# A change to a kernel

A Trainium2 kernel in Tile. Each change is traced through the code before it is run; then its result is given, and at the end why.

## The inputs

From the reference program:

~~~python
D_MODEL = 1024
BATCH = 1
SEQ = 1024
DEPTH = 1
N_MIXERS = 4
EPS = 1e-6
POOL_WINDOWS = (2, 4, 8, 16)
POOL_GROUP = D_MODEL // len(POOL_WINDOWS)
S5_GROUP = 16
S5_GROUPS = D_MODEL // S5_GROUP
S5_STATE = 64
S5_DT_MIN = 1e-3
S5_DT_MAX = 1e-1
LRU_WIDTH = D_MODEL
LRU_BLOCKS = 4
LRU_BLOCK = LRU_WIDTH // LRU_BLOCKS
LRU_CONV = 4
LRU_C = 8.0
SB_HEADS = 16
SB_HEAD_DIM = D_MODEL // SB_HEADS
SB_Q_BLOCK = 128
FFN_HIDDEN = 2816
FFN_CONV = 3
kernel_name = "interleaved_pool_s5_rglru_stickbreak_trunk"
~~~

The reference program's inputs, by name, type and shape:

~~~text
x: float32 [1, 1024, 1024]
norm_mix_g: float32 [1, 1024]
norm_ffn_g: float32 [1, 1024]
pool_w: float32 [1, 4, 256, 256]
pool_b: float32 [1, 1024]
pool_scale: float32 [1, 1024]
s5_lam_re: float32 [0, 64, 64]
s5_lam_im: float32 [0, 64, 64]
s5_log_dt: float32 [0, 64]
s5_b_re: float32 [0, 64, 64, 16]
s5_b_im: float32 [0, 64, 64, 16]
s5_c_re: float32 [0, 64, 16, 64]
s5_c_im: float32 [0, 64, 16, 64]
s5_d: float32 [0, 1024]
s5_w_out: float32 [0, 1024, 2048]
s5_b_out: float32 [0, 2048]
lru_w_in: float32 [0, 1024, 2048]
lru_conv_w: float32 [0, 4, 1024]
lru_conv_b: float32 [0, 1024]
lru_w_a: float32 [0, 4, 256, 256]
lru_b_a: float32 [0, 1024]
lru_w_x: float32 [0, 4, 256, 256]
lru_b_x: float32 [0, 1024]
lru_lam: float32 [0, 1024]
lru_w_out: float32 [0, 1024, 1024]
sb_w_qkv: float32 [0, 1024, 3072]
sb_q_g: float32 [0, 64]
sb_k_g: float32 [0, 64]
sb_w_o: float32 [0, 1024, 1024]
ffn_w_in: float32 [1, 1024, 5632]
ffn_conv_w: float32 [1, 3, 5632]
ffn_conv_b: float32 [1, 5632]
ffn_w_out: float32 [1, 2816, 1024]
~~~

## The kernel

This version passes the check below.

~~~python
from contextlib import ExitStack, nullcontext
import concourse.bass as bass
import concourse.tile as tile
from concourse import mybir
from concourse._compat import with_exitstack
F32 = mybir.dt.float32
F32R = mybir.dt.float32r
BF16 = mybir.dt.bfloat16
AF = mybir.ActivationFunctionType
ALU = mybir.AluOpType
PSUM = bass.MemoryType.PSUM
P = 128
S = 1024
D = 1024
F = 2816
NS = S // P
NK = D // P
NF = F // P
NG = 4
GRP = D // NG
WINDOWS = (2, 4, 8, 16)
HALO = 16
EPS = 1e-6
FOLD = 2 * D**0.5
CW, CB, GM = 0, 3 * 2 * NF, 4 * 2 * NF
GF = GM + NK
NPAR = GF + NK
WIDE = P + HALO
SHORT = P + HALO // 2
NSHORT = 2 * NG - 2
FAC = NG * WIDE // 2
ID = FAC + 2 * NG * HALO
BD = ID + P
NOPS_A = 3
XBUFS = 5
BY_DMA = 4
PAD = 24
NH = 512
HALVES = [slice(0, NH), slice(NH, D)]
NP2 = NF // 2
def woven(t):
    return t.rearrange("p (a b) -> p b a", a=2)
def apart(bank):
    return bank.rearrange("p (b a) -> p a b", a=2)
def halved(t, n=2):
    return t.rearrange("p (a b) -> p a b", a=n)
@with_exitstack
def trunk_kernel(ctx: ExitStack, tc: tile.TileContext, x, consts, par, rows, pool_w, w_in, w_out, out):
    nc = tc.nc
    const = ctx.enter_context(tc.tile_pool(name="const", bufs=1))
    dram = ctx.enter_context(tc.tile_pool(name="dram", bufs=1, space=bass.MemoryType.DRAM))
    ps_x = ctx.enter_context(tc.tile_pool(name="ps_x", bufs=2, space=PSUM))
    nop_a = ctx.enter_context(tc.tile_pool(name="nop_a", bufs=1))
    hls = ctx.enter_context(tc.tile_pool(name="hls", bufs=1))
    work = ctx.enter_context(tc.tile_pool(name="work", bufs=1, side="right"))
    mid = ExitStack()
    n2_pool = mid.enter_context(tc.tile_pool(name="n2_pool", bufs=1, side="right"))
    pre = ExitStack()
    pp = pre.enter_context(tc.tile_pool(name="pre", bufs=1))
    ps_p = pre.enter_context(tc.tile_pool(name="ps_p", bufs=3, space=PSUM))
    def bank2(name):
        return ps_p.tile([P, 2 * NH], F32, tag="ps", name=name)
    def raw_tile(name):
        return work.tile([P, 2, D], F32, tag="raw", name=name, bufs=2)
    def hl_tile(name):
        return hls.tile([P, 2, NH], F32R, tag="hl", name=name, bufs=7)
    def split(src, name, log=None):
        t = hl_tile(name)
        nc.scalar.activation(t[:, 0, :], src, AF.Copy)
        m = nc.vector.tensor_tensor(t[:, 1, :], src, t[:, 0, :].bitcast(F32), ALU.subtract)
        if log is not None:
            log.append(m.ins)
        return t
    xs = {}
    def load_x(j):
        if j < 2 or j >= 2 + XBUFS:
            xs[j] = hls.tile([P, D], F32, tag="hl", name=f"x{j}", bufs=7)
        else:
            xs[j] = pp.tile([P, D], F32, tag="x", name=f"x{j}", bufs=XBUFS)
        for cols in HALVES if j == 0 else [slice(0, D)]:
            nc.sync.dma_start(xs[j][:, cols], x[j * P : (j + 1) * P, cols])
    cst = pp.tile([P, BD], F32, tag="cst", name="cst")
    band = pp.tile([P, NG, WIDE], F32, tag="band", name="band")
    def affine(t, src, op, fill, base, pattern, step):
        nc.gpsimd.affine_select(out=t, in_=src, compare_op=op, fill=fill, base=base, pattern=pattern, channel_multiplier=step)
    rows_raw = raw_tile("rows_raw")
    scale = rows_raw[:, 0, :GRP]
    gain8 = rows_raw[:NK, 1, 2 * P : 3 * P]
    rows8, bias8 = (rows_raw[:NK, 1, i * NH : i * NH + 2 * P].rearrange("k (r p) -> k r p", p=P) for i in range(2))
    bias8 = bias8.bitcast(F32R)
    idle = work.tile([P, NH], BF16, tag="sum", name="idle", bufs=3)
    nc.gpsimd.memset(idle, 0.0)
    nc.vector.memset(scale, 0.0)
    eps_t = const.tile([P, 1], F32, tag="eps", name="eps_t")
    nc.vector.memset(eps_t, D * EPS)
    warm = pp.tile([P, 1], F32, tag="warm", name="warm")
    with tc.issue_after(nc.scalar.dma_start(scale[:NG, :], rows[0].rearrange("(g d) -> g d", d=GRP)).ins):
        nc.scalar.activation(warm, eps_t, AF.Sqrt)
    nc.gpsimd.dma_start(rows8, rows.rearrange("r (k p) -> k r p", p=P))
    pick = pp.tile([P, NG], F32, tag="pick", name="pick")
    nc.gpsimd.memset(pick, 0.0)
    affine(pick, pick, ALU.not_equal, 1.0, 0, [[1, NG]], -1)
    bias_hl = pp.tile([P, D], F32R, tag="bias_hl", name="bias_hl")
    nc.gpsimd.memset(bias_hl.bitcast(F32), 0.0)
    for g, w in enumerate(WINDOWS):
        m = band[:, g, :]
        nc.gpsimd.memset(m, FOLD / w)
        affine(m, m, ALU.is_ge, 0.0, 0, [[1, WIDE]], -1)
        affine(m, m, ALU.is_gt, 0.0, w, [[-1, WIDE]], 1)
        affine(m, m, ALU.not_equal, FOLD / w - FOLD, 0, [[1, WIDE]], -1)
    par_sb = const.tile([P, NPAR + PAD], F32, tag="par", name="par_sb")
    wp_raw = raw_tile("wp_raw").rearrange("p a (c d) -> p (a c) d", d=GRP)
    idle_ps = bank2("idle_ps")[:, :NH]
    def keep_warm(n):
        for _ in range(n):
            nc.tensor.matmul(idle_ps, idle[:, :P], idle, start=True, stop=True)
    keep_warm(7)
    load_x(0)
    nc.sync.dma_start(cst[:, :ID], consts[:, :ID])
    load_x(1)
    nc.sync.dma_start(par_sb[:, GM:NPAR], par[:, GM:])
    nc.sync.dma_start(cst[:, ID:], consts[:, ID:])
    for g in range(0, NG, 2):
        nc.sync.dma_start(wp_raw[:, 2 * g : 2 * g + 4, :], pool_w[g : g + 2].rearrange("g (k p) d -> p (g k) d", p=P))
    load_x(2)
    band0 = cst[:, :FAC].bitcast(BF16).rearrange("p (g s) -> p g s", s=WIDE)
    fac = cst[:, FAC:ID].rearrange("p (c t) -> p c t", t=HALO)
    ident = cst[:, ID:]
    marks = {}
    def rstd_of(src, name, halves=False):
        junk = pp.tile([P, D], BF16, tag="junk", name=f"junk_{name}")
        st = pp.tile([P, 8], F32, tag="st", name=f"st_{name}", bufs=8)
        part, first, ms, root, q, inv, half = (st[:, i : i + 1] for i in range(7))
        bias = eps_t
        if halves:
            bias = first
            nc.scalar.activation(junk[:, :NH], src[:, :NH], AF.Square, accum_out=half)
            nc.vector.tensor_scalar(first, half, D * EPS, None, op0=ALU.add)
            src, junk = src[:, NH:], junk[:, NH:]
        nc.scalar.activation(junk, src, AF.Square, accum_out=part)
        marks[name] = nc.scalar.activation(root, part, AF.Sqrt, bias=bias).ins
        nc.vector.tensor_scalar(ms, part, first if halves else D * EPS, None, op0=ALU.add)
        nc.vector.scalar_tensor_tensor(q, root, root, ms, op0=ALU.mult, op1=ALU.add)
        nc.vector.reciprocal(inv, q)
        return root, inv
    def normed(out, src, r):
        return nc.vector.tensor_scalar(out, src, r[0], r[1], op0=ALU.mult, op1=ALU.mult).ins
    bands, stats = {}, {}
    def mixer_norm(j):
        t = bands[j] = pp.tile([P, NG, WIDE], F32, tag="bandr", name=f"bandr{j}", bufs=2)
        for groups in [slice(0, 2), slice(2, 4)] if j == 0 else [slice(0, NG)]:
            marks[f"band{j}"] = normed(t[:, groups, :], (band if j else band0)[:, groups, :], stats[j])
    def slots(name):
        ps, last = bank2(name), ps_x.tile([P, NH], F32, tag="X", name=f"{name}x")
        return [
            halved(ps)[:, :, : NSHORT // 2 * SHORT].rearrange("p b (c t) -> p b c t", t=SHORT),
            last[:, : 2 * WIDE].rearrange("p (c t) -> p c t", t=WIDE),
        ]
    def parted(t, n):
        return t[:, :NSHORT, :n].rearrange("p (b c) t -> p b c t", b=2), t[:, NSHORT:, : min(2 * n, t.shape[2])]
    def windows(ps, src, weights, n):
        for c in range(NK):
            b, i = divmod(c, NSHORT // 2)
            o, cols = (ps[0][:, b, i], min(n, SHORT)) if c < NSHORT else (ps[1][:, c - NSHORT], n)
            m = nc.tensor.matmul(o[:, :cols], src[:, c * P : (c + 1) * P], weights[:, c // 2, :cols], start=True, stop=True)
        return m.ins
    ones = pp.tile([P, P], F32R, tag="ones", name="ones")
    nc.vector.memset(ones.bitcast(F32), 1.0)
    wps = pp.tile([P, 2 * NG, GRP], F32, tag="wps", name="wps")
    def scale_rows():
        ps = bank2("ps_scale")
        rows_b = [ps[:, g * GRP : (g + 1) * GRP] for g in range(NG)]
        for g in range(NG):
            marks["scale"] = nc.tensor.matmul(rows_b[g], pick[:, g : g + 1].to_broadcast([P, P]), scale, start=True, stop=True).ins
        return rows_b
    def mixer_weights(scale_b, chunks):
        for c in chunks:
            marks["wps"] = nc.vector.scalar_tensor_tensor(
                wps[:, c, :], scale_b[c // 2], par_sb[:, GM + c : GM + c + 1], wp_raw[:, c, :], op0=ALU.mult, op1=ALU.mult
            ).ins
    b8 = rows8[:, 1, :]
    bias_row = dram.tile([1, D], F32, tag="bias_row", name="bias_row")
    biased = {}
    def bias_spread():
        biased["tile"] = work.tile([P, D], F32, tag="ha", name="bias_b", bufs=1)
        nc.sync.dma_start(biased["tile"], bias_row.to_broadcast([P, D]))
    def bias_into(j):
        if j >= BY_DMA:
            biased[j] = nc.gpsimd.dma_start(xs[j], biased["tile"], accum_op=ALU.add).ins
    def pool_bias():
        marks["bias"] = nc.scalar.activation(bias8[:, 0, :], b8, AF.Copy).ins
        marks["bias_dve"] = nc.vector.tensor_tensor(bias8[:, 1, :], b8, bias8[:, 0, :].bitcast(F32), ALU.subtract).ins
        nc.gpsimd.dma_start(bias_row.rearrange("o (k p) -> (o k) p", p=P), b8)
        for l in range(2):
            m = nc.sync.dma_start(bias_hl[l : l + 1, :].bitcast(F32), bias8[:, l, :].bitcast(F32)).ins
        with tc.issue_after(m):
            for j in range(3, NS):
                load_x(j)
                if j == 4:
                    bias_spread()
            marks["loads"] = nc.sync.dma_start(par_sb[:, :GM], par[:, :GM]).ins
    def gain_rows():
        ps = ps_x.tile([P, NH], F32, tag="X", name="ps_gain")[:NK, :P]
        marks["gain_pe"] = nc.tensor.matmul(ps, par_sb[:, GF : GF + NK], ident, start=True, stop=True).ins
        marks["gain"] = nc.scalar.activation(
            gain8.rearrange("k (s a) -> k a s", a=2), ps.rearrange("k (a s) -> k a s", a=2), AF.Copy, scale=FOLD
        ).ins
        gain_row = dram.tile([1, D], F32, tag="gain_row", name="gain_row")
        nc.gpsimd.dma_start(gain_row.rearrange("o (k p) -> (o k) p", p=P), gain8)
        gain_b = pp.tile([P, D], F32, tag="gain_b", name="gain_b")
        marks["gain_load"] = nc.gpsimd.dma_start(gain_b, gain_row.to_broadcast([P, D])).ins
        return gain_b
    ds, gains = {}, []
    def mixer_window(j, ps=None):
        ps = slots(f"psd{j}") if ps is None else ps
        n = WIDE if j < NS - 1 else P
        marks[f"psd{j}"] = windows(ps, xs[j], bands.pop(j), n)
        dh = ds[j] = pp.tile([P, NK, WIDE], F32, tag="dh", name=f"dh{j}", bufs=2)
        if j == 0:
            more, op = fac, ALU.mult
        else:
            more, op = ds["halo"], ALU.add
        for o, m in zip(ps, parted(more, HALO if j == 0 else HALO // 2)):
            o = o[..., : m.shape[-1]]
            marks["first"] = nc.vector.tensor_tensor(o, o, m, op).ins
        for o, i in zip(parted(dh, min(n, SHORT)), ps):
            k = min(n, i.shape[-1])
            marks[f"dh{j}"] = nc.scalar.activation(o[..., :k], i[..., :k], AF.Copy).ins
        ds["halo"] = dh[:, :, P:]
    n2s = {}
    x1_dram = dram.tile([S, D], F32, tag="x1_dram", name="x1_dram")
    def mixer_out(j, stats=True):
        dh = ds.pop(j)
        ps = bank2(f"psy{j}")
        for c in range(NK):
            o = ps[:, c // 2 * GRP : (c // 2 + 1) * GRP]
            m = nc.tensor.matmul(
                o, dh[:, c, :P], wps[:, c, :], start=c % 4 == 0, stop=j >= BY_DMA and c % 4 == 3, skip_group_check=True
            )
        for h in range(0 if j >= BY_DMA else 2):
            cols = slice(h * NH, (h + 1) * NH)
            m = nc.tensor.matmul(ps[:, cols], ones, bias_hl[:, cols], start=False, stop=True, skip_group_check=True)
        marks[f"psy{j}"] = m.ins
        x1 = n2s[j] = xs.pop(j)
        marks[j] = nc.vector.tensor_tensor(x1, ps, x1, ALU.add).ins
        marks[f"x1_{j}"] = nc.sync.dma_start(x1_dram[j * P : (j + 1) * P, :], x1).ins
        if stats:
            mixer_out_stats(j)
    def mixer_out_stats(j):
        n2s[j] = (n2s[j], rstd_of(n2s[j], f"b{j}"))
    def ffn_norm(j):
        x1, r = n2s[j]
        n2 = n2s[j] = pp.tile([P, D], F32, tag="n2", name=f"n2_{j}", bufs=2)
        nc.vector.tensor_tensor(r[1], r[0], r[1], ALU.mult)
        marks[f"n{j}"] = nc.vector.scalar_tensor_tensor(n2, x1, r[1], gains[0], op0=ALU.mult, op1=ALU.mult).ins
    n2f = n2_pool.tile([P, NK, S], F32, tag="n2f", name="n2f")
    nops = {}
    def nop_tile(pool, name):
        return pool.tile([P, 2, 4, NH], F32R, tag="nop", name=name, bufs=NOPS_A if pool is nop_a else 7 - NOPS_A)
    for b in ("B11", "T1", "B21"):
        nops[b] = nop_tile(nop_a, b)
    def ffn_operand(j):
        n2 = n2s.pop(j)
        ps = bank2(f"pst{j}")
        for c in range(NK):
            nc.tensor.transpose(ps[:, c * P : (c + 1) * P], n2[:, c * P : (c + 1) * P], ident)
        ps3 = ps.rearrange("p (c a s) -> p c a s", c=NK, a=2)
        lo, hi = slice(0, 4), slice(4, 8)
        half, q = divmod(j, NS // 2)
        cols = slice(q * P // 2, (q + 1) * P // 2)
        here, first = (n2f[:, :, h * NH : (h + 1) * NH].rearrange("p c (a s) -> p c a s", a=2)[:, :, :, cols] for h in (half, 0))
        if half == 0:
            split_n(nops["B11"], ps3[:, lo], cols)
            split_n(nops["B21"], ps3[:, hi], cols)
            nc.scalar.activation(here, ps3, AF.Copy)
            return
        b11, b12, b22 = first[:, lo], ps3[:, lo], here[:, hi]
        nc.scalar.activation(b22, ps3[:, hi], AF.Copy)
        sub(b11, b11, b12)
        marks["T1"] = split_n(nops["T1"], b11, cols)
        sub(here[:, lo], b22, b12)
    def split_n(t, src, cols=None, ks=slice(None)):
        h, l = (t[:, i, ks] if cols is None else t[:, i].rearrange("p k (a s) -> p k a s", a=2)[:, :, :, cols] for i in range(2))
        hi = nc.scalar.activation(h, src, AF.Copy).ins
        return hi, nc.vector.tensor_tensor(l, src, h.bitcast(F32), ALU.subtract).ins
    order = [j + k * NP2 for j in range(NP2) for k in range(2)]
    raws, sums, aops = {}, {}, {}
    def load_in(n):
        raws[n] = raw_tile(f"win{n}")
        nc.sync.dma_start(raws[n], w_in[order[n]])
    def sub(out, a, b):
        nc.vector.tensor_tensor(out, a, b, ALU.subtract)
    def add(out, a, b):
        nc.vector.tensor_tensor(out, a, b, ALU.add)
    def tmp(name):
        return work.tile([P, NH], F32, tag="sum", name=name, bufs=3)
    def sums_in(n, *names):
        def more(out, a):
            nc.gpsimd.dma_start(out, a, accum_op=ALU.add)
        a11, a12, a21, a22 = (raws[n][:, i, k * NH : (k + 1) * NH] for i in range(2) for k in range(2))
        for name in names:
            if name == "load":
                s3 = sums[n, "S3"] = tmp(f"S3_{n}")
                with tc.issue_after(marks["loads" if n < 2 else f"x1_{NS - 1}"]):
                    nc.sync.dma_start(s3, w_in[order[n]][:, 0, :NH])
            elif name == "S3":
                more(sums[n, "S3"], a21)
            elif name == "S1":
                more(a21, a22)
            elif name == "S2":
                sums[n, "S2"] = a11
                more(a11, a21)
            else:
                sums[n, "S4"] = a12
                more(a12, a11)
    def prep_in(n, op):
        a11, a12, a21, a22 = (raws[n][:, i, k * NH : (k + 1) * NH] for i in range(2) for k in range(2))
        if op in ("S1", "S2") and (n, "S3") not in sums:
            s3 = sums[n, "S3"] = tmp(f"S3_{n}")
            add(s3, a11, a21)
            add(a21, a21, a22)
        if op in ("S2", "S4") and (n, "S2") not in sums:
            sums[n, "S2"] = a11
            add(a11, a21, a11)
        if op == "S4" and (n, "S4") not in sums:
            add(a12, a12, a11)
        if op == "S3":
            src = sums[n, "S3"]
        else:
            src = {"A11": a11, "A12": a12, "S1": a21, "A22": a22, "S2": a11, "S4": a12}[op]
        log = []
        aops[n, op] = split(src, f"{op}s_{n}", log)
        marks[op, n] = log[0]
        if op == "A22" and n + 2 < NF:
            load_in(n + 2)
            sums_in(n + 2, "load", "S3", "S1")
    def product(bank, a, b, opens):
        m = 0
        for k in range(4):
            ks = slice(k * P, (k + 1) * P)
            for i, l in ((0, 0), (0, 1), (1, 0)):
                nc.tensor.matmul(bank, a[:, i, ks], woven(b[:, l, k, :]), start=opens and m == 0, stop=m == 11, skip_group_check=not opens)
                m += 1
    STEPS = {
        "P1": ("A11", "B11", "X"), "P6": ("S2", "T2", "Y"), "P5": ("S1", "T1", "Z"), "P2": ("A12", "B21", "X"),
        "P7": ("S3", "T3", "Y"), "P3": ("S4", "B22", "Z"), "P4": ("A22", "T4", "Y"),
    }
    banks, hid = {}, {}
    def small(tag, name, bufs):
        return work.tile([P, NH], F32, tag=tag, name=name, bufs=bufs)
    def multiply(n, p):
        a, b, z = STEPS[p]
        opens = p in ("P1", "P6", "P5")
        if opens:
            pool = ps_x if z == "X" else ps_yz
            banks[n, z] = pool.tile([P, NH], F32, tag=z, name=f"{z}{n}")
        product(banks[n, z], aops.pop((n, a)), nops[b], opens)
    def step(n, p):
        a, b, z = STEPS[p]
        if (n, a) in aops:
            multiply(n, p)
        bank = banks[n, z]
        tt = nc.vector.tensor_tensor
        if p == "P1":
            hid[n, "q1"] = small("q1", f"q1_{n}", 2)
            nc.scalar.activation(hid[n, "q1"], bank, AF.Copy, scale=-1.0)
        elif p == "P2":
            hid[n, "a"] = work.tile([P, S], F32, tag="ha", name=f"ha{n}", bufs=1)
            nc.scalar.activation(hid[n, "a"][:, :NH], bank, AF.Copy)
        elif p == "P6":
            hid[n, "q2"] = tmp(f"q2_{n}") if n < 2 else late.tile([P, NH], F32, tag="q2", name=f"q2_{n}", bufs=2)
            marks[f"q2_{n}"] = tt(hid[n, "q2"], bank, hid[n, "q1"], ALU.subtract).ins
        elif p == "P5":
            hid[n, "r"] = left.tile([P, NH], F32, tag="r", name=f"r_{n}", bufs=2)
            tt(hid[n, "r"], hid[n, "q1"], bank, ALU.subtract)
        elif p == "P7":
            hid[n, "b"] = late.tile([P, S], F32, tag="hb", name=f"hb{n}", bufs=1)
            m = tt(hid[n, "b"][:, NH:], hid[n, "r"], bank, ALU.subtract).ins
            if n < 2:
                with tc.issue_after(m):
                    tt(hid[n, "a"][:, NH:], banks[n, "Z"], hid[n, "q2"], ALU.add)
                    for k in ((10, 11), (14,))[n]:
                        prep_event(k + LOOK)
        elif p == "P3":
            if n >= 2:
                tt(hid[n, "a"][:, NH:], bank, hid[n, "q2"], ALU.add)
        else:
            tt(hid[n, "b"][:, :NH], hid[n, "q1"], bank, ALU.subtract)
    def conv(src, f, kind):
        t = late.tile([P, S], F32, tag=kind, name=f"{kind}{f}", bufs=2)
        w = [par_sb[:, CW + 3 * f + i : CW + 3 * f + i + 1] for i in range(3)]
        nc.scalar.activation(t, src, AF.Identity, bias=par_sb[:, CB + f : CB + f + 1], scale=w[2])
        nc.vector.scalar_tensor_tensor(t[:, 1:], src[:, : S - 1], w[1], t[:, 1:], op0=ALU.mult, op1=ALU.add)
        nc.vector.scalar_tensor_tensor(t[:, 2:], src[:, : S - 2], w[0], t[:, 2:], op0=ALU.mult, op1=ALU.add)
        return t
    g_dram = [dram.tile([P, S], F32, tag=f"g{j}", name=f"g_dram{j}") for j in range(NF)]
    def gated(n):
        j = order[n]
        val = conv(hid[n, "a"], j, "val")
        gate = conv(hid[n, "b"], NF + j, "gate")
        nc.scalar.activation(gate, gate, AF.Silu)
        nc.vector.tensor_tensor(val, val, gate, ALU.mult)
        nc.sync.dma_start(g_dram[j], val)
    events = [(n, p) for p in ("P1", "P2") for n in range(2)]
    events += [(n, p) for p in ("P5", "P3") for n in range(2)] + [(n, p) for n, p in ((0, "P6"), (1, "P6"), (0, "P7"), (0, "P4"), (1, "P7"), (1, "P4"))]
    events += [(n, p) for n in range(2, NF) for p in STEPS]
    LOOK = 5
    def prep_event(k):
        if k < len(events):
            n, p = events[k]
            prep_in(n, STEPS[p][0])
    def event(k):
        if k >= 4 and k not in (9, 10, 11, 14):
            prep_event(k + LOOK)
        n, p = events[k]
        step(n, p)
        if p == "P4":
            gated(n)
    def stat(j):
        if j in xs and j not in stats:
            stats[j] = rstd_of(xs[j], f"a{j}", halves=j == 0)
    first = slots("psd0")
    scale_b = scale_rows()
    stat(0)
    mixer_norm(0)
    with tc.issue_after(marks["band0"]):
        nc.vector.tensor_tensor(b8, b8, rows8[:, 0, :], ALU.mult)
        stat(1)
    with tc.issue_after(marks["scale"]), tc.issue_after(marks["a1"]):
        mixer_window(0, first)
    with tc.issue_after(marks["first"]):
        mixer_norm(1)
    with tc.issue_after(marks["band1"]):
        mixer_weights(scale_b, range(1))
    with tc.issue_after(marks["dh0"]), tc.issue_after(marks["wps"]):
        pool_bias()
    with tc.issue_after(marks["bias_dve"]):
        mixer_weights(scale_b, range(1, 2 * NG))
    with tc.issue_after(marks["psd0"]), tc.issue_after(marks["bias"]):
        gains.append(gain_rows())
    with tc.issue_after(marks["gain"]), tc.issue_after(marks["wps"]):
        stat(2)
    with tc.issue_after(marks["gain_pe"]), tc.issue_after(marks["a2"]), tc.issue_after(marks["wps"]):
        mixer_window(1)
    with tc.issue_after(marks["first"]):
        mixer_norm(2)
    with tc.issue_after(marks["psd1"]), tc.issue_after(marks["band2"]), tc.issue_after(marks["dh1"]):
        mixer_out(0)
        stat(3)
    for j in range(2, NS + 4):
        if 2 < j < NS:
            mixer_norm(j)
        if j == 3:
            with tc.issue_after(marks["band3"]):
                ffn_norm(0)
        if 1 <= j - 1 < NS and j > 2:
            mixer_window(j - 1)
            bias_into(j - 1)
        if j == NS + 1:
            with tc.issue_after(marks[f"n{NS - 2}"]):
                prep_event(4)
        if 1 <= j - 2 < NS:
            with tc.issue_after(marks["S1", 0] if j == NS + 1 else marks[f"band{min(j, 4)}"]):
                mixer_out(j - 2)
        if 1 <= j - 2 < NS:
            ffn_norm(j - 2)
        if 0 <= j - 4 < NS:
            ffn_operand(j - 4)
        if j in (4, 6):
            load_in(j // 2 - 2)
            sums_in(j // 2 - 2, "load")
        if j == 4:
            sums_in(0, "S3")
        if j == 6:
            with tc.issue_after(biased[5]):
                sums_in(1, "S3")
                sums_in(0, "S1")
        if 6 <= j <= 8:
            with tc.issue_after(marks[j - 2]), tc.issue_after(marks[f"b{j - 3}"]):
                for k in {6: (0,), 7: (1, 2), 8: (3,)}[j]:
                    prep_event(k)
        if j == 7:
            with tc.issue_after(biased[6]):
                sums_in(0, "S2")
        if j == 8:
            with tc.issue_after(biased[7]):
                sums_in(1, "S1")
                sums_in(0, "S4")
                sums_in(1, "S2", "S4")
        if j in (8, 10, 11):
            event((8, 10, 11).index(j))
        stat(j + 1)
        stat(j + 2)
    pre.close()
    nop_b = ctx.enter_context(tc.tile_pool(name="nop_b", bufs=1))
    left = ctx.enter_context(tc.tile_pool(name="left", bufs=1))
    ps_yz = ctx.enter_context(tc.tile_pool(name="ps_yz", bufs=3, space=PSUM))
    for b in ("T2", "T3", "B22", "T4"):
        nops[b] = nop_tile(nop_b, b)
    for k in range(4, 4 + LOOK):
        if k != 4:
            with tc.issue_after(marks["T1"][1] if k == 8 else marks[NS - 1]), tc.issue_after(marks[f"b{NS - 1}"]):
                prep_event(k)
    s0, s1 = slice(0, NH), slice(NH, S)
    lo, hi = slice(0, 4), slice(4, 8)
    halves = [slice(0, 2), slice(2, 4)]
    t1, t3, b22, t4 = n2f[:, lo, s0], n2f[:, lo, s1], n2f[:, hi, s1], n2f[:, hi, s0]
    event(3)
    with tc.issue_after(marks["T1"][0]), tc.issue_after(marks["T1"][1]):
        event(4)
        for ks in halves:
            split_n(nops["B22"], b22[:, ks], ks=ks)
    event(5)
    event(6)
    for ks in halves:
        nc.vector.scalar_tensor_tensor(b22[:, ks], b22[:, ks], -1.0, t1[:, ks], op0=ALU.mult, op1=ALU.subtract)
        split_n(nops["T2"], b22[:, ks], ks=ks)
    event(7)
    prep_event(9 + LOOK)
    sums_in(2, "S2")
    event(8)
    for ks in halves:
        split_n(nops["T3"], t3[:, ks], ks=ks)
    event(9)
    for ks in halves:
        nc.vector.scalar_tensor_tensor(t4[:, ks], b22[:, ks], -1.0, t4[:, ks], op0=ALU.mult, op1=ALU.subtract)
        split_n(nops["T4"], t4[:, ks], ks=ks)
    mid.close()
    late_stack = ExitStack()
    late = late_stack.enter_context(tc.tile_pool(name="late", bufs=1, side="right"))
    event(10)
    multiply(2, "P1")
    for k in range(11, len(events)):
        event(k)
    late_stack.close()
    fin = ctx.enter_context(tc.tile_pool(name="fin", bufs=1, side="right"))
    free = []
    def take(name):
        if not free:
            take.n += 1
            if take.n <= 2:
                t = raw_tile(f"blk{take.n}").rearrange("p a (b s) -> p (a b) s", s=NH)
            elif take.n <= 9:
                pool = nop_a if take.n in (3, 5, 6) else nop_b
                t = pool.tile([P, 8, NH], F32, tag="nop", name=f"blk{take.n}", bufs=NOPS_A if pool is nop_a else 7 - NOPS_A)
            else:
                return work.tile([P, NH], F32, tag="q1", name=f"blk_{name}", bufs=2)
            free.extend(t[:, i, :] for i in range(t.shape[1]))
        return free.pop(0)
    take.n = 0
    s_half = (s0, s1)
    src = {
        "A11": lambda f: g_dram[f][:, s0], "A21": lambda f: g_dram[f][:, s1],
        "A12": lambda f: g_dram[f + NP2][:, s0], "A22": lambda f: g_dram[f + NP2][:, s1],
        "B11": lambda f: w_out[f * P : (f + 1) * P, s0], "B12": lambda f: w_out[f * P : (f + 1) * P, s1],
        "B21": lambda f: w_out[(f + NP2) * P : (f + NP2 + 1) * P, s0],
        "B22": lambda f: w_out[(f + NP2) * P : (f + NP2 + 1) * P, s1],
    }
    blk = {}
    def load_block(name, f):
        t = blk[name, f] = take(f"{name}_{f}")
        nc.sync.dma_start(t, src[name](f))
    streamed = {}
    def load_stream(name, f):
        load_stream.n += 1
        t = streamed[name, f] = fin.tile([P, NH], F32, tag="stream", name=f"{name}s_{f}", bufs=4) if load_stream.n % 3 else tmp(f"{name}s_{f}")
        nc.sync.dma_start(t, src[name](f))
    load_stream.n = 0
    def do_sum(name, f):
        a11, a21, a22, b11, b12, b22 = (blk.get((k, f)) for k in ("A11", "A21", "A22", "B11", "B12", "B22"))
        out, l, r, op = {
            "T1": (b11, b12, b11, sub), "S1": (a21, a21, a22, add), "S2": (a11, a21, a11, sub),
            "T2": (b11, b22, b11, sub), "T3": (b12, b22, b12, sub), "S3": (a21, a22, a11, sub),
        }[name]
        op(out, l, r)
    WHERE = {
        "P1": ("A11", "B11"), "P2": ("A12", "B21"), "P5": ("A21", "B11"), "P6": ("A11", "B11"),
        "P3": ("A12", "B22"), "P7": ("A21", "B12"), "P4": ("A22", "B21"),
    }
    def prep_out(p, f):
        l, r = (streamed.pop((k, f)) if k in ("A12", "B21") else blk[k, f] for k in WHERE[p])
        if p == "P3":
            sub(l, l, blk["A11", f])
        if p == "P4":
            sub(r, r, blk["B11", f])
        return split(l, f"oA{p}_{f}"), split(r, f"oB{p}_{f}", lasts)
    chains = {"P1": ("X", True), "P2": ("Y", True), "P5": ("X", True), "P6": ("Y", True), "P3": ("X", False), "P7": ("Y", False), "P4": ("X", True)}
    oevents = [(p, f) for p in chains for f in range(NP2)]
    obanks, oops, zs = {}, {}, {}
    def z_tile(name, i):
        return fin.tile([P, NH], F32, tag="z", name=f"{name}_{i}", bufs=12)
    chores, lasts, asked = [], [], {}
    def z_start(name, rows_, cols):
        def load(i):
            z = zs[name, i] = z_tile(name, i)
            r = rows_ * NH + i * P
            nc.sync.dma_start(z, x1_dram[r : r + P, s_half[cols]])
        def base(i):
            z = zs[name, i]
            add(z, z, zs["q1", i])
        chores.extend([(load, (0, 1)), (load, (2, 3))] + [(base, (i,)) for i in range(4)])
    def z_add(name, set_, rows_, cols, last, rest=None):
        banks_ = [obanks[set_, i] for i in range(4)]
        def go(i):
            parts = [(slice(0, NH // 2), banks_[i])]
            if rest is not None and i == 3:
                parts = [(slice(0, NH // 4), banks_[i][:, : NH // 2]), (slice(NH // 4, NH // 2), rest[:, : NH // 2])]
            for c, bank in parts:
                z = halved(zs[name, i])[:, :, c]
                add(z, apart(bank), z)
                if last:
                    r = rows_ * NH + i * P
                    nc.sync.dma_start(halved(out[r : r + P, s_half[cols]])[:, :, c], z)
        chores.extend((go, (i,)) for i in range(4))
    for f in range(NP2):
        load_block("A11", f)
        load_block("B11", f)
    todo = [("B12", f) for f in range(NP2)] + [(name, f) for f in range(NP2) for name in ("A21", "A22")] + [("B22", f) for f in range(NP2)]
    OLOOK, TAIL, STREAMS = 2, 3, 6
    SLOOK = OLOOK + STREAMS // 2 - 1
    NEEDS = {"P5": ("T1", "S1"), "P6": ("S2", "T2"), "P7": ("S3", "T3")}
    ahead = [(name, f) for name in ("T1", "S1", "S2", "T2", "T3", "S3") for f in range(NP2)]
    def earliest(name, f):
        place = {"T1": f, "S2": f, "T2": 2 * NP2 + f, "S3": 2 * NP2 + f}.get(name, 0) - OLOOK
        return max([place, SLOOK + 1] + [asked.get((k, f), len(oevents)) - SLOOK + 4 for k in {"T1": ("B12",), "S1": ("A21", "A22"), "T2": ("B22",), "T3": ("B22",)}.get(name, ())])
    for k in range(-SLOOK, len(oevents)):
        p, f = oevents[k + SLOOK] if k + SLOOK < len(oevents) else (None, 0)
        for _ in range({"P1": 2, "P2": 1, "P5": 1}.get(p, 0)):
            asked[todo[0]] = k + SLOOK
            load_block(*todo.pop(0))
        for name in {"P2": ("A12", "B21"), "P3": ("A12",), "P4": ("B21",)}.get(p, ()):
            load_stream(name, f)
        if k < -OLOOK:
            continue
        with tc.issue_after(lasts[-1]) if lasts else nullcontext():
            room = 4
            if k + OLOOK < len(oevents):
                e = oevents[k + OLOOK]
                for name in NEEDS.get(e[0], ()):
                    if (name, e[1]) in ahead:
                        do_sum(name, e[1])
                        ahead.remove((name, e[1]))
                        room -= 1
                oops[e] = prep_out(*e)
                room -= 2 + (e[0] in ("P3", "P4"))
            if k < 0:
                continue
            p, f = oevents[k]
            if chores and f:
                do, args = chores.pop(0)
                with tc.issue_after(lasts[-1]) if p == "P4" and f > 6 else nullcontext():
                    for i in args:
                        do(i)
                room -= 1
            while room > 0 and ahead and k >= earliest(*ahead[0]):
                do_sum(*ahead.pop(0))
                room -= 1
        set_, opens = chains[p]
        if f == 0 and opens:
            for i in range(4):
                tag = ("XXYY" if set_ == "X" else "YZZZ")[i]
                pool = ps_x if tag == "X" else ps_yz
                obanks[set_, i] = pool.tile([P, NH], F32, tag=tag, name=f"o{p}{i}")
        if k >= len(oevents) - TAIL:
            if f < NP2 - 1:
                continue
            rest = ps_yz.tile([P, NH], F32, tag="Z", name="rest")
            second = slice(NH // 2, NH)
            z = halved(zs["z21", 3])[:, :, NH // 4 :]
            add(z, apart(obanks[set_, 3][:, second]), z)
            steps = [(i, g, slice(0, NH), obanks[set_, i]) for i in range(3) for g in range(NP2 - TAIL, NP2)]
            steps += [(3, g, c, t[:, : NH // 2]) for c, t in ((slice(0, NH // 2), obanks[set_, 3]), (second, rest)) for g in range(NP2 - TAIL, NP2)]
        else:
            steps = [(i, f, slice(0, NH), obanks[set_, i]) for i in range(4)]
        for i, g, c, bank in steps:
            a, b = oops[p, g]
            alone = opens and (p, i) != ("P4", 3)
            for m, (u, v) in enumerate(((0, 0), (0, 1), (1, 0))):
                first = g == (NP2 - TAIL if c.start else 0) and m == 0
                nc.tensor.matmul(
                    bank, a[:, u, i * P : (i + 1) * P], woven(b[:, v, :])[:, c.start // 2 : c.stop // 2, :],
                    start=opens and first, stop=g == NP2 - 1 and m == 2, skip_group_check=not alone,
                )
        if f == NP2 - 1:
            if p == "P1":
                for i in range(4):
                    zs["q1", i] = z_tile("q1", i)
                    nc.scalar.activation(halved(zs["q1", i]), apart(obanks["X", i]), AF.Copy)
                z_start("z11", 0, 0)
            elif p == "P2":
                z_add("z11", "Y", 0, 0, True)
                z_start("z22", 1, 1)
            elif p == "P5":
                z_add("z22", "X", 1, 1, False)
                z_start("z12", 0, 1)
            elif p == "P6":
                z_add("z12", "Y", 0, 1, False)
            elif p == "P3":
                z_add("z12", "X", 0, 1, True)
                z_start("z21", 1, 0)
            elif p == "P7":
                z_add("z22", "Y", 1, 1, True)
                z_add("z21", "Y", 1, 0, False)
            else:
                z_add("z21", "X", 1, 0, True, rest)
                while chores:
                    do, args = chores.pop(0)
                    for i in args:
                        do(i)
def constants():
    import numpy as np
    r, t, h = np.arange(P)[:, None], np.arange(WIDE), np.arange(HALO)
    fac = [np.tile(w / np.minimum(h + 1, w), (P, 2)) for w in WINDOWS]
    inside = [(r > t - w) & (r <= t) for w in WINDOWS]
    first = [(m - np.eye(P, WIDE) * np.minimum(t + 1, w)) / w * FOLD for m, w in zip(inside, WINDOWS)]
    def packed(blocks):
        bits = np.concatenate(blocks, axis=1).astype(np.float32).view(np.uint32)
        assert not (bits & 0xFFFF).any()
        return np.ascontiguousarray((bits >> 16).astype(np.uint16)).view(np.float32)
    turn = np.eye(P).reshape(P, P // 2, 2).transpose(0, 2, 1).reshape(P, P)
    blocks = [packed(first)] + fac + [turn]
    return np.concatenate([b.astype(np.float32) for b in blocks], axis=1)
def kernel(**inputs):
    import numpy as _np
    import concourse.bacc as _bacc
    import concourse.tile as _tile
    from concourse import mybir as _mybir
    from concourse.bass_utils import run_bass_kernel_spmd as _run
    a = {k: _np.asarray(v) for k, v in inputs.items()}
    columns = lambda v, n: v.reshape(n, P).T
    conv_w = a["ffn_conv_w"][0].reshape(3, 2 * NF, P).transpose(2, 1, 0).reshape(P, 3 * 2 * NF)
    arrays = {
        "x": a["x"][0],
        "consts": constants(),
        "par": _np.concatenate(
            [conv_w, columns(a["ffn_conv_b"][0], 2 * NF), columns(a["norm_mix_g"][0], NK), columns(a["norm_ffn_g"][0], NK)], axis=1
        ),
        "rows": _np.stack([a["pool_scale"][0], a["pool_b"][0]]),
        "pool_w": a["pool_w"][0],
        "w_in": a["ffn_w_in"][0].reshape(NK, P, 2, NF, P).transpose(3, 1, 2, 0, 4).reshape(NF, P, 2, D),
        "w_out": a["ffn_w_out"][0],
    }
    arrays = {f"in_{k}_dram": _np.ascontiguousarray(v) for k, v in arrays.items()}
    nc = _bacc.Bacc("TRN2", target_bir_lowering=False, num_devices=1)
    args = [
        nc.dram_tensor(k, v.shape, _mybir.dt.from_np(v.dtype), kind="ExternalInput").ap() for k, v in arrays.items()
    ]
    args.append(nc.dram_tensor("out_0_dram", (S, D), F32, kind="ExternalOutput").ap())
    with _tile.TileContext(nc) as tc:
        trunk_kernel(tc, *args)
    r = _run(nc, [arrays], core_ids=[0])
    return r.results[0]["out_0_dram"].reshape(1, S, D)
~~~

## The check

Each version is built for the chip and then run in the instruction-level simulator with its race detector on. The run must end, and the outputs must be finite and agree with the reference within bounds. A version can fail by a data race, a semaphore race, a deadlock, NaN or inf, wrong values, a read of memory that it has not written, or a refusal by the build. The simulator fills memory that was never written with NaN and refuses most reads of bytes that still belong to an earlier tile. Tile gives a tile its slot at its first write; tiles of one tag take their slots in the order in which the code first writes them, while other ready work may be reordered; a deadlock over slots is found when the kernel is built.

## Change 1, to the kernel above

~~~diff
--- before.py
+++ after.py
@@ -275,7 +275,7 @@
             nc.scalar.activation(here, ps3, AF.Copy)
             return
         b11, b12, b22 = first[:, lo], ps3[:, lo], here[:, hi]
-        nc.scalar.activation(b22, ps3[:, hi], AF.Copy)
+        marks["turned"] = nc.scalar.activation(b22, ps3[:, hi], AF.Copy).ins
         sub(b11, b11, b12)
         marks["T1"] = split_n(nops["T1"], b11, cols)
         sub(here[:, lo], b22, b12)
@@ -379,6 +379,7 @@
             if n < 2:
                 with tc.issue_after(m):
                     tt(hid[n, "a"][:, NH:], banks[n, "Z"], hid[n, "q2"], ALU.add)
+                with tc.issue_after(m if n else marks["q2_1"]):
                     for k in ((10, 11), (14,))[n]:
                         prep_event(k + LOOK)
         elif p == "P3":
@@ -465,7 +466,8 @@
         if 1 <= j - 2 < NS:
             ffn_norm(j - 2)
         if 0 <= j - 4 < NS:
-            ffn_operand(j - 4)
+            with tc.issue_after(marks[f"n{NS - 1}" if j == NS + 2 else f"n{max(j - 4, 0)}"]):
+                ffn_operand(j - 4)
         if j in (4, 6):
             load_in(j // 2 - 2)
             sums_in(j // 2 - 2, "load")
@@ -499,7 +501,7 @@
         nops[b] = nop_tile(nop_b, b)
     for k in range(4, 4 + LOOK):
         if k != 4:
-            with tc.issue_after(marks["T1"][1] if k == 8 else marks[NS - 1]), tc.issue_after(marks[f"b{NS - 1}"]):
+            with tc.issue_after(marks["T1"][1] if k > 6 else marks[f"n{NS - 1}"]), tc.issue_after(marks["turned" if k > 6 else f"b{NS - 1}"]):
                 prep_event(k)
     s0, s1 = slice(0, NH), slice(NH, S)
     lo, hi = slice(0, 4), slice(4, 8)
@@ -517,7 +519,6 @@
         split_n(nops["T2"], b22[:, ks], ks=ks)
     event(7)
     prep_event(9 + LOOK)
-    sums_in(2, "S2")
     event(8)
     for ks in halves:
         split_n(nops["T3"], t3[:, ks], ks=ks)
~~~

### Trace

1. The hunks, in order.
   - Hunk 1 names the ACT copy into `b22` as `marks["turned"]`; no buffer changes.
   - Hunk 2 moves `prep_event` 15 and 16 (n=0) behind `marks["q2_1"]` instead of `m`; 19 (n=1) keeps `m`. Tags touched: `hl`, `sum`, `raw`.
   - Hunk 3 puts `ffn_operand(j-4)` behind an `n{..}` mark. Tags touched: `ps`, `n2`, `nop`, and tile `n2f`.
   - Hunk 4 changes the marks for preps 5..8.
   - Hunk 5 drops `sums_in(2, "S2")`, an accumulating DMA on `raws[2]`.

2. Do all the marks exist when read? `ffn_norm(0)` is traced at j=3 and `ffn_norm(j-2)` from j=3, so n0 and n1 exist before j=4. At j=4 the key is n0, at j=7 it is n3. At j=10 it is n7, set at j=9; at j=11 it is n7 again. `turned` is set for half==1, operands 4..7, before the loop that reads it. `marks["T1"]` is a pair by then. `q2_1` is set in `step(1,"P6")`, event 9; the reader is event 10. No missing name.

3. Can hunk 3 close a cycle? Its DVE instructions wait for n{j-4}, which their transposes need anyway through `n2`. The real addition is operand 6 after n7. n7 needs an `n2` slot of two, freed by operand 5's transposes. It also needs psy7 and the b7 statistics. The `ps` order is psd7, psy6, pst4, psy7, pst5, pst6 over 3 slots. psy7 needs a release among the first three, pst5 one among the next; none of those readers waits for n7. Only pst6 is held until n7, and n7 never asks for pst6 or pst7. This is acyclic.

4. Hunk 4: prep 5 is S1 of n=1, 6 is S4 of 0, 7 is S4 of 1, 8 is S2 of 0. The `hl` order is x7, e0..e8 over 7 slots. e7 and e8 need releases from x7 (after n7 and its store) and from the products of e0 onward. `turned` and `T1[1]` belong to operand 7, which reads no `hl` tile. Preps 7 and 8 can therefore wait for them. Preps 5 and 6 wait for n7, traced before them. The dropped b7 edge carried no data.

5. Hunk 5: who now makes S2 for n=2? Event 6 calls `prep_event(11)`, that is (0,"A22"), which runs `load_in(2)` and `sums_in(2, "load", "S3", "S1")`. Prep 15 is (2,"P6"), op S2. `(2,"S3")` is in `sums`, so the first block is skipped. `(n, "S2") not in sums` holds, so `add(a11, a21, a11)` runs on DVE. a21 already holds a21+a22, so the value equals the removed DMA's. The tracked accesses order the add after the S1 DMA.

6. Is a11 overwritten before A11 is split? Prep 14 is traced after event 7 and prep 15 within event 10, so the write follows the read. Prep 17 (A12, a12) is traced at the start of event 12, and 19 (S4, `add(a12, a12, a11)`) inside that event's step. A12 is read first. n=3 onward already uses this same branch with the same sums. `add` has fp32 SBUF operands of [128,512], with both inputs starting at partition 0: legal for DVE, no mixed quadrants.

7. Does gating prep 15 on q2_1 deadlock over `sum` (3 slots)? First writes run idle, S3_0, S3_1, S3_2, S3_3, q2_0, q2_1. With S3_2, S3_3 and q2_0 live, q2_1 needs one released. S3_2 is read by prep 18, whose `hl` tile comes after e15; e15's ACT write needs prep 15's add, now held behind q2_1. That path alone would be a cycle.

8. However, slots come from a free pool, and q2_0 can be the one freed. Its reader is `tt(hid[n, "a"][:, NH:], banks[n, "Z"], hid[n, "q2"], ALU.add)`, still behind `m` and outside the moved block. `m` needs Y0, r_0, e10 and hb0. hb0 needs `n2f` released by the T4 splits, none of which waits for q2_1. ha0 is already live; ha1 waits for `gated(0)`, which this chain does not need. So T4, m, the q2_0 add, q2_1, then prep 15 is a finite order.

9. `hl` around it: e15 needs e8 released and e16 needs e9, by the products of events 8 and 9. These PE products need no q2_1 write; the Y1 bank has its own slot of three. e10 for m is already split. Prep 19 keeps `m` and follows e17.

10. Weighing: the edges are pure order and data hazards stay tracked. The riskiest new access is the DVE add into `raws[2]` a11 behind q2_1. Its value is closed by `add(a11, a21, a11)` after A11's split, and its progress by the q2_0 add staying under `m`. A small risk remains in slot choice. The forecast is that it passes.

Verdict before the run: it passes the check (chance of passing: 86 in 100).

### Result

The version passed the check.

## Why change 1 passed

A near version deadlocked:

~~~text
DeadlockException: Deadlock detected!
Tile blk3_3814 (needed by I-3816, InstDMACopy from kernel.py::562) is waiting for a slot of tag 'nop' of pool 'nop_a' (bufs=3); all of that tag's slots are held by B11_152, B21_154, T1_153.
Tile ha1_817 (needed by I-818, InstActivation from kernel.py::369) is waiting for a slot of tag 'ha' of pool 'work' (bufs=1); all of that tag's slots are held by ha0_776.
Tile q2_1_945 (needed by I-946, InstTensorTensor from kernel.py::372) is waiting for a slot of tag 'sum' of pool 'work' (bufs=3); all of that tag's slots are held by S3_2_864, S3_3_909, q2_0_926.
[cut]
~~~

From that version to this one:

~~~diff
--- before.py
+++ after.py
@@ -378,6 +378,7 @@
             m = tt(hid[n, "b"][:, NH:], hid[n, "r"], bank, ALU.subtract).ins
             if n < 2:
-                with tc.issue_after(m), tc.issue_after(marks["q2_1"]):
+                with tc.issue_after(m):
                     tt(hid[n, "a"][:, NH:], banks[n, "Z"], hid[n, "q2"], ALU.add)
+                with tc.issue_after(m if n else marks["q2_1"]):
                     for k in ((10, 11), (14,))[n]:
                         prep_event(k + LOOK)
~~~

The break could most easily come over the three `sum` slots. `q2_1` asks for its slot while all three are held by S3_2, S3_3 and q2_0, as the near version's message lists. S3_2's reader, prep 18, needs an `hl` tile behind prep 15, and this change holds prep 15 behind `marks["q2_1"]`, so only q2_0 can free a slot.

Its last reader is `tt(hid[n, "a"][:, NH:], banks[n, "Z"], hid[n, "q2"], ALU.add)`. Here that add stands under `with tc.issue_after(m):` alone. `m` needs the P7 product and hb0, neither of which waits for q2_1. The order m, add, q2_1, prep 15 is finite.

The near version put the same add under `tc.issue_after(marks["q2_1"])` too. The add waited for q2_1's write, and q2_1 waited for the slot that only the add could release: exactly the `Tile q2_1_945` line. The ha1 line follows, since `gated(0)` needs that add's output before ha0 is freed. The blk3 line is likely downstream as well. The rule comes from the code and the message: the only instruction that can free a slot may not be ordered behind the write of the tile waiting for it. That deadlock is found in the build, so no program reaches a chip.

The trace in hindsight. The forecast was right. Step 8 decided it, with step 7's slot list: it named q2_0 as the tile to be freed and its add as lying outside the moved block, which is the near version's fault. The message confirms the three holders counted in step 7. Recounted: events 14 to 20 belong to n=2, prep 15 is S2, and e15 takes the slot of e8 among seven, as in step 9. Step 4 leaves out that e6 already needs a release, since x7 and e0 to e5 fill seven slots; its conclusion stands. The result settles the doubt over slot choice and over dropping `sums_in(2, "S2")`, in the build and simulator; a chip was not run.

To carry over. When an issue edge makes instructions wait for the write of a tile, list the holders of that tile's tag at that moment, and check that the last reader of at least one holder stays outside the edge and depends on nothing behind it.
